# A change to a kernel

A Trainium2 kernel in Tile. Each change is traced through the code before it is run; then its result is given, and at the end why.

## The inputs

From the reference program:

~~~python
D_MODEL = 1024
BATCH = 1
SEQ = 512
DEPTH = 2
CHUNK = 64
POOL_WIDTH = D_MODEL // 2
POOL_WINDOWS = (2, 4, 8, 16)
N_POOL_GROUPS = len(POOL_WINDOWS)
POOL_GROUP = POOL_WIDTH // N_POOL_GROUPS
ATTN_WIDTH = D_MODEL - POOL_WIDTH
HEAD_DIM = 64
N_HEADS = ATTN_WIDTH // HEAD_DIM
ROPE_DIM = HEAD_DIM // 4
ROPE_THETA = 500000.0
IDX_HEADS = 8
IDX_DIM = 64
IDX_ROPE_DIM = IDX_DIM // 4
TOPK_MAX = 256
Q_BLOCK = 64
D_FF = 4 * D_MODEL
EPS = 1e-6
SPLITS = (POOL_WIDTH, ATTN_WIDTH, ATTN_WIDTH, ATTN_WIDTH, IDX_HEADS * IDX_DIM, IDX_DIM, IDX_HEADS)
IN_WIDTH = sum(SPLITS)
SPLIT_POINTS = tuple(int(v) for v in np.cumsum(SPLITS)[:-1])
kernel_name = "hymba_pool_dsa_sandwich_trunk"
_drawn_inputs = setup_inputs
def setup_inputs(seed: int = 0) -> dict:
    key = jax.random.key(seed)
    ks = jax.random.split(key, 12)
    f32 = jnp.float32
    def gain(k):
        return 1.0 + 0.02 * jax.random.normal(k, (DEPTH, D_MODEL), f32)
    x = jax.random.normal(ks[0], (BATCH, SEQ, D_MODEL), f32)
    positions = jnp.broadcast_to(jnp.arange(SEQ, dtype=jnp.int32)[None, :], (BATCH, SEQ)).astype(jnp.int32)
    return {
        "x": x,
        "positions": positions,
        "g_pre_mix": gain(ks[1]),
        "w_in": jax.random.normal(ks[2], (DEPTH, D_MODEL, IN_WIDTH), f32) * D_MODEL ** -0.5,
        "w_pool": jax.random.normal(ks[3], (DEPTH, N_POOL_GROUPS, POOL_GROUP, POOL_GROUP), f32) * POOL_GROUP ** -0.5,
        "pool_scale": 1.0 + 0.02 * jax.random.normal(ks[4], (DEPTH, POOL_WIDTH), f32),
        "w_out": jax.random.normal(ks[5], (DEPTH, D_MODEL, D_MODEL), f32) * D_MODEL ** -0.5,
        "g_post_mix": gain(ks[6]),
        "g_pre_ffn": gain(ks[7]),
        "w_ff1": jax.random.normal(ks[8], (DEPTH, D_MODEL, D_FF), f32) * D_MODEL ** -0.5,
        "w_ff2": jax.random.normal(ks[9], (DEPTH, D_FF, D_MODEL), f32) * D_FF ** -0.5,
        "g_post_ffn": gain(ks[10]),
    }
def setup_inputs(seed=0):
    import zlib
    import numpy as np
    out = dict(_drawn_inputs(seed))
    spreads = {}
    factors = {'pool_scale': 9.402,
     'g_pre_ffn': 2.922,
     'g_post_ffn': 9.391,
     'g_pre_mix': 2.849,
     'g_post_mix': 3.01}
    for name, (base, spread) in spreads.items():
        noise = np.random.default_rng([zlib.crc32(name.encode()), seed]).standard_normal(out[name].shape)
        drawn = base * np.exp(spread * noise) if base else spread * noise
        out[name] = __import__('jax').numpy.asarray(drawn.astype(out[name].dtype))
    for name, factor in factors.items():
        out[name] = (out[name] * factor).astype(out[name].dtype)
    return out
~~~

## The kernel

This version passes the check below. Parts that the changes do not touch are left out, as marked.

~~~python
import math
from contextlib import ExitStack
import numpy as np
import concourse.bass as bass
import concourse.tile as tile
from concourse import mybir
from concourse.masks import make_identity
from concourse._compat import with_exitstack
F32 = mybir.dt.float32
F32R = mybir.dt.float32r
I32 = mybir.dt.int32
AF = mybir.ActivationFunctionType
OP = mybir.AluOpType
P = 128
S = 512
NT = S // P
D = 1024
KC = D // P
# ... lines 19 to 23 left out
TOPK = 128
EPS = 1e-6
ROPE_THETA = 500000.0
WINDOWS = (2, 4, 8, 16)
IDX_W = 584
WMAX = 584
# ... lines 30 to 35 stand in the diff
def mod_2pi_pieces(value, bits, count):
    out, rest = [], value
    for _ in range(count):
        if rest == 0.0:
            out.append(0.0)
            continue
        e = math.floor(math.log2(abs(rest))) - bits + 1
        piece = round(rest / 2.0 ** e) * 2.0 ** e
        out.append(piece)
        rest -= piece
    return out
def two_pi_exact():
    from fractions import Fraction
    return 2 * Fraction(314159265358979323846264338327950288419716939937510, 10 ** 50)
def centred_pieces(power, bits, count):
    from fractions import Fraction
    tp = two_pi_exact()
    if power is None:
        rest = tp
    else:
        v = Fraction(2 ** power)
        rest = v - round(v / tp) * tp
    out = []
    for _ in range(count):
        f = abs(float(rest))
        e = math.floor(math.log2(f)) - bits + 1
        unit = Fraction(2) ** e
        piece = round(rest / unit) * unit
# ... lines 64 to 72 stand in the diff
        self.n_load = self.n_split = 0
        self.raw = {}
        self.split_engine = lambda i: "pool"
    def add(self, src, r0, nrows, c0, ncols):
        ids = []
        for r in range(r0, r0 + nrows, 2 * P):
            k = len(self.loads)
            n = min(2, (r0 + nrows - r) // P)
            self.loads.append((src, r, n, c0, ncols))
            for j in range(n):
                ids.append(len(self.chunks))
                self.chunks.append((k, j, ncols))
        return ids
    def start(self):
        for _ in range(NRAW):
            self._load()
        for _ in range(NWS):
            self._split()
    def _load(self):
        if self.n_load >= len(self.loads):
            return
        src, r, n, c0, ncols = self.loads[self.n_load]
# ... lines 95 to 108 stand in the diff
        raw = self.raw[k][:, j, :n]
# ... lines 110 to 117 stand in the diff
    def get(self, i):
        assert i < self.n_split, (i, self.n_split)
        return self.tiles[i]
    def done(self):
        self._split()
@with_exitstack
# ... lines 124 to 144 stand in the diff
        return t4p.tile([P, 1024], F32R, name=name, tag="t4")
# ... lines 146 to 161 stand in the diff
        p["idx"] = ws.add(w_in[l], 0, D, OFF_I, IDX_W)
        p["k"] = ws.add(w_in[l], 0, D, OFF_K, 512)
# ... lines 164 to 175 stand in the diff
                p["ff1", b] = ws.add(w_ff1[l], 0, D, 512 * b, 512)
            for hf in range(2):
                p["ff2", g, hf] = ws.add(w_ff2[l], 1024 * g, 1024, 512 * hf, 512)
        plan.append(p)
    gains = {}
# ... lines 181 to 187 stand in the diff
    identf = cst.tile([P, P], F32, name="identf")
    make_identity(nc, identf)
    ident = cst.tile([P, P], F32R, name="ident")
    dve.tensor_copy(ident, identf)
    neg_half = cst.tile([P, 1], F32, name="neg_half")
    pool.memset(neg_half, -0.5)
    recip = cst.tile([P, 16], F32, name="recip")
# ... lines 195 to 208 stand in the diff
        invt = cst.tile([P, 1, 8], F32, name="invt")
        for j in range(8):
            pool.memset(invt[:, 0, j:j + 1], float(inv[j]))
        shp = [P, NT, 8]
        buf = t4p.tile([P, 8, NT, 8], F32, name="ropebuf", tag="t4")
        ang, m1, m2, nn, tv, a2, a3, a4 = [buf[:, i] for i in range(8)]
        dve.tensor_tensor(ang, posf.to_broadcast(shp), invt.to_broadcast(shp), op=OP.mult)
        def nearest(dst, src, e):
            magic = 1.5 * 2.0 ** (23 + e)
            dve.tensor_scalar(dst, src, magic, None, op0=OP.add)
            dve.tensor_scalar(dst, dst, magic, None, op0=OP.subtract)
        def madd(acc, src, c):
            dve.scalar_tensor_tensor(acc, src, c, acc, op0=OP.mult, op1=OP.add)
        nearest(m1, ang, 21)
        dve.tensor_tensor(tv, ang, m1, op=OP.subtract)
        nearest(m2, tv, 11)
        dve.tensor_tensor(tv, tv, m2, op=OP.subtract)
        dve.tensor_scalar(m1, m1, 2.0 ** -21, None, op0=OP.mult)
        dve.tensor_scalar(m2, m2, 2.0 ** -11, None, op0=OP.mult)
# ... lines 228 to 232 left out
        dve.tensor_scalar(nn, tv, 1.0 / (2.0 * math.pi), None, op0=OP.mult)
# ... lines 234 to 241 left out
        dve.scalar_tensor_tensor(a3, a2, -1.0, a2, op0=OP.mult, op1=OP.max)
        dve.tensor_scalar(a4, a3, -1.0, math.pi / 2.0, op0=OP.mult, op1=OP.add)
        for hf in range(2):
            act.activation(sinT[:, :, 8 * hf:8 * hf + 8], a2, AF.Sin)
            act.activation(cosT[:, :, 8 * hf:8 * hf + 8], a4, AF.Sin)
    rope_tables()
    def rstd_of(parts):
        r = small(4, "rstd")
        if len(parts) == 2:
            dve.tensor_tensor(r[:, 0:1], parts[0], parts[1], op=OP.add)
# ... lines 252 to 254 left out
        dve.tensor_scalar(r[:, 1:2], s, 1.0 / D, EPS, op0=OP.mult, op1=OP.add)
        pool.tensor_tensor(r[:, 2:3], r[:, 1:2], neg_half, op=OP.pow)
        return r[:, 2:3]
    def pre_norm(t, gain):
        big = t8("h").bitcast(F32)
        h = big[:, 0:D]
        ss = small(1, "ss")
        act.activation(big[:, D:2 * D], xs[t], AF.Square, accum_out=ss)
        rs = rstd_of([ss])
        for hf in range(2):
            c = slice(512 * hf, 512 * hf + 512)
            dve.scalar_tensor_tensor(h[:, c], xs[t][:, c], rs, gain[:, c], op0=OP.mult, op1=OP.mult)
            ps = pm("hT")
            for j in range(4):
                pe.transpose(ps[:, j * P:(j + 1) * P], h[:, (4 * hf + j) * P:(4 * hf + j + 1) * P], identf)
            pv = ps.rearrange("p (a b) -> p a b", a=4)
            hi = A[:, 0, 4 * hf:4 * hf + 4, t * P:(t + 1) * P]
            act.activation(hi, pv, AF.Copy)
            dve.tensor_tensor(A[:, 1, 4 * hf:4 * hf + 4, t * P:(t + 1) * P], pv, hi.bitcast(F32),
                              op=OP.subtract)
    def post_norm(t, halves, gain):
        big = t8("pn").bitcast(F32)
        ss = small(2, "ss2")
        for hf in range(2):
            act.activation(big[:, 512 * hf:512 * hf + 512], halves[hf], AF.Square,
                           accum_out=ss[:, hf:hf + 1])
        rs = rstd_of([ss[:, 0:1], ss[:, 1:2]])
        for hf in range(2):
            c = slice(512 * hf, 512 * hf + 512)
            dve.scalar_tensor_tensor(big[:, c], halves[hf], rs, gain[:, c], op0=OP.mult, op1=OP.mult)
            dve.tensor_tensor(xs[t][:, c], xs[t][:, c], big[:, c], op=OP.add)
    PASSES = ((0, 0), (0, 1), (1, 0))
    def mm3(ps, lhs, rhs, first, last):
        for i, (a, b) in enumerate(PASSES):
            pe.matmul(ps, lhs(a), rhs(b), start=first and i == 0, stop=last and i == 2)
    def tok(t):
        return slice(t * P, (t + 1) * P)
    def rope(row, t, heads):
        v = row.rearrange("p (h d) -> p h d", d=HD)[:, :, 0:16]
        tmp = t2("rt")[:, :heads * 32].rearrange("p (a h d) -> p a h d", a=2, h=heads)
        shp = [P, heads, 16]
        dve.tensor_tensor(tmp[:, 0], v, cosT[:, t:t + 1, :].to_broadcast(shp), op=OP.mult)
        dve.tensor_tensor(tmp[:, 1], v, sinT[:, t:t + 1, :].to_broadcast(shp), op=OP.mult)
        dve.tensor_tensor(v[:, :, 0:8], tmp[:, 0, :, 0:8], tmp[:, 1, :, 8:16], op=OP.subtract)
        dve.tensor_tensor(v[:, :, 8:16], tmp[:, 0, :, 8:16], tmp[:, 1, :, 0:8], op=OP.add)
    def heads_stacked(dst_hl, row, heads):
        r = row.rearrange("p (h o d) -> p h o d", o=1, d=HD)
        act.activation(dst_hl[:, :, 0:1], r, AF.Copy)
        dve.tensor_tensor(dst_hl[:, :, 1:2], r, dst_hl[:, :, 0:1].bitcast(F32), op=OP.subtract)
    def heads_doubled(dst, row, heads):
        r = row.rearrange("p (h o d) -> p h o d", o=1, d=HD).to_broadcast([P, heads, 2, HD])
        act.activation(dst[:, 0], r, AF.Copy)
        dve.tensor_tensor(dst[:, 1], r, dst[:, 0].bitcast(F32), op=OP.subtract)
    def transposed(dst, srcs, eng):
        ps = pm("tr", F32R)
        n = len(srcs)
        for j, s_ in enumerate(srcs):
            pe.transpose(ps[:, j * P:(j + 1) * P], s_, ident)
        pv = ps[:, :n * P].rearrange("p (a b) -> p a b", a=n)
        if eng == "act":
            act.activation(dst, pv, AF.Copy)
        else:
            dve.tensor_copy(dst, pv)
    def fl(ap):
        return ap.rearrange("p a b -> p (a b)")
    for t in range(NT):
        pre_norm(t, gains["pre_mix", 0])
    for l in range(DEPTH):
# ... lines 323 to 332 stand in the diff
        work, iqS = {}, {}
        score = {}
        for t in range(NT):
            n = P * (t + 1)
            banks = [psg.tile([P, 512], F32, name="pi", tag="pg")[:, :292] for _ in range(2)]
            for kc in range(KC):
                w = ws.get(p["idx"][kc])
                for hf in range(2):
                    mm3(banks[hf], lambda a: A[:, a, kc, tok(t)],
                        lambda b: w[:, b, 292 * hf:292 * hf + 292], kc == 0, kc == KC - 1)
                if t == NT - 1:
                    ws.done()
            row = t2("irow")
            act.activation(row[:, 0:292], banks[0], AF.Copy)
            act.activation(row[:, 292:576], banks[1][:, 0:284], AF.Copy)
            iw = small(8, "iw")
            act.activation(iw, banks[1][:, 284:292], AF.Copy, scale=float(np.float32(8 ** -0.5)))
            rope(row[:, :576], t, 9)
            hl = t4("ihl")
            hs = hl[:, :].rearrange("p (h a d) -> p h a d", h=8, a=2)
            heads_stacked(hs, row[:, 0:512], 8)
            ikh = t4("ikh")[:, 0:256].rearrange("p (a h o d) -> p a h o d", a=2, h=1, o=2)
            heads_doubled(ikh, row[:, 512:576], 1)
            iq = t4("iqS").rearrange("p (h n) -> p h n", h=8)
            for g in range(2):
                transposed(iq[:, 4 * g:4 * g + 4], [hl[:, (4 * g + j) * P:(4 * g + j + 1) * P] for j in range(4)],
                           "act" if g else "dve")
            transposed(ikD[:, :, tok(t)], [ikh[:, a].rearrange("p h o d -> p (h o d)") for a in range(2)], "act")
# ... lines 361 to 367 stand in the diff
                act.activation(r, ps, AF.Relu, scale=0.125)
                if h == 0:
                    dve.tensor_scalar(acc, r, iw[:, 0:1], 0.0, op0=OP.mult, op1=OP.add)
                else:
                    dve.scalar_tensor_tensor(acc, r, iw[:, h:h + 1], acc, op0=OP.mult, op1=OP.add)
            pool.memset(acc[0:64, n - 64:n], NOT_ALLOWED)
        bias = {}
        def select(t):
            n = P * (t + 1)
            acc = score[t]
            b = wkp.tile([P, n], F32, name=f"bias{t}", tag=f"bias{t}")
            bias[t] = b
            if n > TOPK:
                m8 = small(8, "m8")
                for i in range(TOPK // 8):
                    src = acc if i == 0 else b
                    dve.max(m8, src)
                    dve.match_replace(b, m8, src, REPLACED)
                dve.tensor_scalar(b, b, 2.0 * NOT_ALLOWED, None, op0=OP.is_le)
            else:
                dve.tensor_scalar(b, acc, 0.9 * NOT_ALLOWED, None, op0=OP.is_gt)
            dve.scalar_tensor_tensor(b, acc, 0.0, b, op0=OP.mult, op1=OP.is_lt)
            dve.tensor_scalar(b, b, 1.0, MASKED, op0=OP.subtract, op1=OP.mult)
        def rows_block(ids, evac):
            banks = [pg() for _ in range(NT)]
            for kc in range(KC):
                w = ws.get(ids[kc])
                for t in range(NT):
                    mm3(banks[t], lambda a: A[:, a, kc, tok(t)], lambda b: w[:, b, :512],
                        kc == 0, kc == KC - 1)
                ws.done()
            for t in range(NT):
                evac(t, banks[t])
        def evac_k(t, ps):
            row = t2("krow")[:, :512]
            act.activation(row, ps, AF.Copy)
            rope(row, t, H)
            hl = t4("khl")
            heads_stacked(hl.rearrange("p (h a d) -> p h a d", h=8, a=2), row, 8)
            for g in range(2):
                transposed(kS[:, 4 * g:4 * g + 4, tok(t)],
                           [hl[:, (4 * g + j) * P:(4 * g + j + 1) * P] for j in range(4)],
                           "act" if g else "dve")
        def evac_q(t, ps):
# ... lines 412 to 419 stand in the diff
        def evac_v(t, ps):
# ... lines 421 to 474 stand in the diff
                    st = small(4, "st")
                    dve.tensor_tensor_reduce(s, ps, bias[t], 1.0, -3.0e38, OP.add, OP.max, st[:, 0:1])
                    dve.tensor_scalar(st[:, 1:2], st[:, 0:1], -0.125, None, op0=OP.mult)
                    act.activation(s, s, AF.Exp, scale=0.125, bias=st[:, 1:2], accum_out=st[:, 2:3])
                    dve.reciprocal(st[:, 3:4], st[:, 2:3])
                    dve.tensor_scalar(s, s, st[:, 3:4], None, op0=OP.mult)
                    pt = pm("pt")
                    for c in range(nk):
                        pe.transpose(pt[:, c * P:(c + 1) * P], s[:, c * P:(c + 1) * P], identf)
# ... lines 484 to 523 stand in the diff
        facc = None
        for g in range(4):
# ... lines 526 to 553 stand in the diff
                        w = ws.get(ids[kc])
                        for j in range(4):
                            mm3(banks[j], lambda a: w[:, a, j * P:(j + 1) * P], lambda b: A[:, b, kc, :],
                                kc == 0, kc == KC - 1)
                        ws.done()
                    for j in range(4):
                        evac_f(j, banks[j], slice(0, S))
            if facc is None:
                facc = c0p.tile([P, NT, D], F32, name="facc", tag="c0")
            for hf in range(2):
                ids = p["ff2", g, hf]
                cs = slice(512 * hf, 512 * hf + 512)
                banks = [pg() for _ in range(NT)]
                last = g == 3 and hf == 1
# ... lines 568 to 574 stand in the diff
                    ws.done()
                if last:
                    for t in range(NT):
                        for c in range(4, KC):
                            step(c, t)
                            if t == NT - 1:
                                ws.done()
                for t in range(NT):
                    if g == 0:
                        act.activation(facc[:, t, cs], banks[t], AF.Copy)
                    else:
                        dve.tensor_tensor(facc[:, t, cs], banks[t], facc[:, t, cs], op=OP.add)
        for t in range(NT):
            post_norm(t, [facc[:, t, 0:512], facc[:, t, 512:1024]], gains["post_ffn", l])
# ... lines 589 to 595 stand in the diff
    import concourse.bacc as bacc
    from concourse.bass_utils import run_bass_kernel_spmd
    nc = bacc.Bacc("TRN2", target_bir_lowering=False, num_devices=1, dynamic_dma_scratch_size=1024)
    arrays, args = {}, []
    for name in _INS:
        a = np.ascontiguousarray(inputs[name])
        arrays[f"in_{name}_dram"] = a
        args.append(nc.dram_tensor(f"in_{name}_dram", a.shape, mybir.dt.from_np(a.dtype),
                                   kind="ExternalInput").ap())
    args.append(nc.dram_tensor("out_0_dram", (1, S, D), F32, kind="ExternalOutput").ap())
    with tile.TileContext(nc) as tc:
        hymba_trunk(tc, *args)
    r = run_bass_kernel_spmd(nc, [arrays], core_ids=[0])
    return r.results[0]["out_0_dram"]
~~~

## The check

Each version is built for the chip and then run in the instruction-level simulator with its race detector on. The run must end, and the outputs must be finite and agree with the reference within bounds. A version can fail by a data race, a semaphore race, a deadlock, NaN or inf, wrong values, a read of memory that it has not written, or a refusal by the build. The simulator fills memory that was never written with NaN and refuses most reads of bytes that still belong to an earlier tile. Tile gives a tile its slot at its first write; tiles of one tag take their slots in the order in which the code first writes them, while other ready work may be reordered; a deadlock over slots is found when the kernel is built.

## Change 1, to the kernel above

~~~diff
--- before.py
+++ after.py
@@ -30,6 +30,7 @@
 OFF_POOL, OFF_Q, OFF_K, OFF_V, OFF_I = 0, 512, 1024, 1536, 2048
 NWS = 8
 NRAW = 2
+OUT_ORDER = (0, 1, 2, 3, 4, 5, 6, 7)
 REPLACED = -3.0e38
 NOT_ALLOWED = -1.0e38
 MASKED = 1.0e30
@@ -64,9 +65,188 @@
         out.append(float(piece))
         rest -= piece
     return out
+class Planner:
+    LATENCY = {("pe", "pe"): 0, ("pe", "act"): 197, ("pe", "dve"): 197,
+               ("act", "act"): 34, ("act", "dve"): 152, ("act", "pe"): 377, ("act", "pool"): 170,
+               ("dve", "dve"): 127, ("dve", "act"): 128, ("dve", "pe"): 362, ("dve", "pool"): 203,
+               ("pool", "pool"): 102, ("pool", "dve"): 74, ("pool", "act"): 100, ("pool", "pe"): 309}
+    DMA_LANDS = 1600
+    CELL = 64
+    def __init__(self, nc):
+        self.nc = nc
+        self.ops = []
+        self.writer, self.readers = {}, {}
+        self.rings, self.before, self.first = {}, {}, {}
+        self.touched = {}
+    def engine(self, name, real):
+        return _Recorder(self, name, real)
+    def new_tile(self, ring, bufs, ap):
+        tiles = self.rings.setdefault(ring, [])
+        name = ap.tensor.name
+        self.before[name] = (tiles[-bufs] if len(tiles) >= bufs else None, tiles[-1] if tiles else None)
+        self.touched[name] = []
+        tiles.append(name)
+    def cells(self, ap):
+        name = ap.tensor.name
+        if name not in self.touched:
+            return None, ()
+        dims = list(ap.ap)
+        step = dims[0][0]
+        start, off = divmod(ap.offset, step) if step else (0, ap.offset)
+        rows = dims[0][1]
+        halves = (0, 1) if rows > 64 else ((1,) if start >= 64 else (0,))
+        offs = [off]
+        for st, n in dims[1:-1]:
+            offs = [o + st * i for o in offs for i in (range(n) if st else (0,))]
+        st, n = dims[-1] if len(dims) > 1 else (1, 1)
+        width = 1 + abs(st) * (n - 1)
+        out = set()
+        for o in offs:
+            for c in range(o // self.CELL, (o + width - 1) // self.CELL + 1):
+                for h in halves:
+                    out.add((name, c, h))
+        return name, out
+    def record(self, engine, cost, fn, writes, reads):
+        i = len(self.ops)
+        deps, soft = set(), set()
+        names = set()
+        for ap in list(writes) + list(reads):
+            name, _ = self.cells(ap)
+            if name is None or name in names:
+                continue
+            names.add(name)
+            if not self.touched[name]:
+                old, prev = self.before[name]
+                if old is not None:
+                    deps.update(self.touched[old])
+                    self.touched[old] = None
+                if prev is not None and self.touched[prev]:
+                    soft.add(self.touched[prev][0])
+            assert self.touched[name] is not None, ("used after its slot went on", name)
+            self.touched[name].append(i)
+        for ap in reads:
+            for c in self.cells(ap)[1]:
+                if c in self.writer:
+                    deps.add(self.writer[c])
+                self.readers.setdefault(c, []).append(i)
+        for ap in writes:
+            for c in self.cells(ap)[1]:
+                if c in self.writer:
+                    deps.add(self.writer[c])
+                deps.update(self.readers.get(c, ()))
+                self.writer[c] = i
+                self.readers[c] = []
+        deps.discard(i)
+        self.ops.append((engine, cost, fn, deps, soft - deps))
+    def lag(self, a, b):
+        ea, eb = self.ops[a][0], self.ops[b][0]
+        if ea == "sp":
+            return self.DMA_LANDS
+        return self.LATENCY.get((ea, eb), 150)
+    def issue(self):
+        import heapq
+        ops = self.ops
+        n = len(ops)
+        succ = [[] for _ in range(n)]
+        missing = [0] * n
+        for i, (_, _, _, deps, soft) in enumerate(ops):
+            for d in deps:
+                succ[d].append((i, True))
+            for d in soft:
+                succ[d].append((i, False))
+            missing[i] = len(deps) + len(soft)
+        rank = [0.0] * n
+        for i in range(n - 1, -1, -1):
+            tail = 0.0
+            for j, hard in succ[i]:
+                tail = max(tail, rank[j] + (self.lag(i, j) if hard else -ops[i][1]))
+            rank[i] = ops[i][1] + tail
+        ready = [0.0] * n
+        free, waiting, able = {}, {}, {}
+        for e in {o[0] for o in ops}:
+            free[e], waiting[e], able[e] = 0.0, [], []
+        for i in range(n):
+            if not missing[i]:
+                heapq.heappush(waiting[ops[i][0]], (0.0, i))
+        left = n
+        while left:
+            best = None
+            for e in free:
+                if able[e]:
+                    t = free[e]
+                elif waiting[e]:
+                    t = max(free[e], waiting[e][0][0])
+                else:
+                    continue
+                if best is None or t < best[0]:
+                    best = (t, e)
+            t, e = best
+            while waiting[e] and waiting[e][0][0] <= t:
+                _, i = heapq.heappop(waiting[e])
+                heapq.heappush(able[e], (self.key(i, rank), i))
+            _, i = heapq.heappop(able[e])
+            end = t + ops[i][1]
+            free[e] = end
+            ops[i][2]()
+            left -= 1
+            for j, hard in succ[i]:
+                ready[j] = max(ready[j], end + self.lag(i, j) if hard else t)
+                missing[j] -= 1
+                if not missing[j]:
+                    heapq.heappush(waiting[ops[j][0]], (ready[j], j))
+        self.planned = max(free.values())
+    def key(self, i, rank):
+        return -rank[i]
+class _Ring:
+    def __init__(self, planner, pool, bufs):
+        self.planner, self.pool, self.bufs = planner, pool, bufs
+    def tile(self, shape, dtype, name, tag=None):
+        ap = self.pool.tile(shape, dtype, name=name, tag=tag or name)
+        self.planner.new_tile((id(self.pool), tag or name), self.bufs, ap)
+        return ap
+class _Recorder:
+    def __init__(self, planner, name, real):
+        self.planner, self.name, self.real = planner, name, real
+    def __getattr__(self, method):
+        def call(*args, **kw):
+            out = kw["out"] if "out" in kw else args[0]
+            writes = [out] + ([kw["accum_out"]] if kw.get("accum_out") is not None else [])
+            if method == "tensor_tensor_reduce":
+                writes.append(args[7])
+            reads = [a for k, a in list(enumerate(args))[1:] + list(kw.items())
+                     if isinstance(a, bass.AP) and k not in ("out", "accum_out") and all(a is not w for w in writes)]
+            self.planner.record(self.name, self.cost(method, args, kw, out, reads),
+                                lambda: getattr(self.real, method)(*args, **kw), writes, reads)
+        return call
+    def cost(self, method, args, kw, out, reads):
+        def free(ap):
+            return math.prod(c for _, c in list(ap.ap)[1:])
+        def psum(ap):
+            return ap.space == bass.MemoryType.PSUM
+        n = free(out)
+        scalars = sum(free(a) == 1 and n > 1 for a in reads)
+        if self.name == "pe":
+            if method == "transpose":
+                return 56 if args[1].dtype == F32R else 109
+            return max(n / 2.4 + 2.5, 107 if free(args[1]) > 64 else 56)
+        if self.name == "act":
+            accum = kw.get("accum_out") is not None
+            return (53 if any(psum(a) for a in reads[:1]) else 93) + n / 1.2 + 93 * (accum + scalars)
+        if self.name == "dve":
+            if method in ("max", "match_replace"):
+                return 70 + 1.04 * free(args[-1] if method == "max" else args[2])
+            fast = method in ("tensor_copy", "tensor_scalar") and not any(psum(a) for a in [out] + reads)
+            return 70 + (0.52 if fast else 1.04) * n + 60 * scalars
+        if self.name == "pool":
+            if method == "memset":
+                return 50
+            return (70 + 1.2 * n) if method == "tensor_scalar" else (464 if n == 1 else 50 + 2.3 * n)
+        nbytes = math.prod(c for _, c in out.ap) * 4
+        return max(450.0, nbytes / 360.0)
 class WeightStream:
-    def __init__(self, nc, raw_pool, ws_pool):
-        self.nc, self.raw_pool, self.ws_pool = nc, raw_pool, ws_pool
+    def __init__(self, engines, raw_pool, ws_pool):
+        self.act, self.dve, self.pool, self.sp = engines
+        self.raw_pool, self.ws_pool = raw_pool, ws_pool
         self.loads = []
         self.chunks = []
         self.tiles = []
@@ -95,14 +275,13 @@
         t = self.raw_pool.tile([P, 2, WMAX], F32, name="wraw")
         self.raw[self.n_load] = t
         self.n_load += 1
-        self.nc.sync.dma_start(
+        self.sp.dma_start(
             t[:, :n, :ncols],
             src[r:r + n * P, c0:c0 + ncols].rearrange("(c p) n -> p c n", p=P))
     def _split(self):
         i = self.n_split
         if i >= len(self.chunks):
             return
-        nc = self.nc
         k, j, n = self.chunks[i]
         while k >= self.n_load:
             self._load()
@@ -110,8 +289,8 @@
         w = self.ws_pool.tile([P, 2, WMAX], F32R, name="ws")
         self.tiles.append(w)
         self.n_split += 1
-        nc.scalar.activation(w[:, 0, :n], raw, AF.Copy)
-        eng = nc.vector if self.split_engine(i) == "dve" else nc.gpsimd
+        self.act.activation(w[:, 0, :n], raw, AF.Copy)
+        eng = self.dve if self.split_engine(i) == "dve" else self.pool
         eng.tensor_tensor(w[:, 1, :n], raw, w[:, 0, :n].bitcast(F32), op=OP.subtract)
         if j == self.loads[k][2] - 1:
             self._load()
@@ -124,21 +303,31 @@
 def hymba_trunk(ctx: ExitStack, tc: tile.TileContext, x, positions, g_pre_mix, w_in, w_pool,
                 pool_scale, w_out, g_post_mix, g_pre_ffn, w_ff1, w_ff2, g_post_ffn, out):
     nc = tc.nc
-    pe, act, dve, pool = nc.tensor, nc.scalar, nc.vector, nc.gpsimd
-    cst = ctx.enter_context(tc.tile_pool(name="cst", bufs=1))
-    c0p = ctx.enter_context(tc.tile_pool(name="c0p", bufs=1))
-    c1p = ctx.enter_context(tc.tile_pool(name="c1p", bufs=1))
-    c2p = ctx.enter_context(tc.tile_pool(name="c2p", bufs=1))
-    gp = ctx.enter_context(tc.tile_pool(name="gp", bufs=2))
-    rawp = ctx.enter_context(tc.tile_pool(name="rawp", bufs=NRAW))
-    wsp = ctx.enter_context(tc.tile_pool(name="wsp", bufs=NWS))
-    t8p = ctx.enter_context(tc.tile_pool(name="t8p", bufs=2))
-    t4p = ctx.enter_context(tc.tile_pool(name="t4p", bufs=4))
-    t2p = ctx.enter_context(tc.tile_pool(name="t2p", bufs=6))
-    wkp = ctx.enter_context(tc.tile_pool(name="wkp", bufs=1))
-    tiny = ctx.enter_context(tc.tile_pool(name="tiny", bufs=8))
-    psg = ctx.enter_context(tc.tile_pool(name="psg", bufs=4, space=bass.MemoryType.PSUM))
-    psm = ctx.enter_context(tc.tile_pool(name="psm", bufs=4, space=bass.MemoryType.PSUM))
+    planner = Planner(nc)
+    pe, act, dve, pool, sp = [planner.engine(n, e) for n, e in (
+        ("pe", nc.tensor), ("act", nc.scalar), ("dve", nc.vector), ("pool", nc.gpsimd), ("sp", nc.sync))]
+    ctx.enter_context(tc.manual_schedule())
+    ctx.enter_context(nc.allow_non_contiguous_dma("rows of four bytes: positions and scales"))
+    def ring(name, bufs, space=bass.MemoryType.SB):
+        return _Ring(planner, ctx.enter_context(tc.tile_pool(name=name, bufs=bufs, space=space)), bufs)
+    cst = ring("cst", 1)
+    c0p = ring("c0p", 1)
+    c1p = ring("c1p", 1)
+    c2a = ring("c2a", 1)
+    c2b = ring("c2b", 1)
+    gp = ring("gp", 2)
+    rawp = ring("rawp", NRAW)
+    wsp = ring("wsp", NWS)
+    t8p = ring("t8p", 2)
+    t4p = ring("t4p", 4)
+    mxp = ring("mxp", 1)
+    t2p = ring("t2p", 6)
+    wkp = ring("wkp", 1)
+    tiny = ring("tiny", 4)
+    psg = ring("psg", 4, space=bass.MemoryType.PSUM)
+    psm = ring("psm", 2, space=bass.MemoryType.PSUM)
+    pss = ring("pss", 1, space=bass.MemoryType.PSUM)
+    pso = ring("pso", 1, space=bass.MemoryType.PSUM)
     def t8(name):
         return t8p.tile([P, 2048], F32R, name=name, tag="t8")
     def t4(name):
@@ -146,16 +335,18 @@
     def t2(name):
         return t2p.tile([P, WMAX], F32, name=name, tag="t2")
     def small(n, name):
-        return tiny.tile([P, 8], F32, name=name, tag="tiny")[:, :n]
+        return tiny.tile([P, 8], F32, name=name, tag=name)[:, :n]
     def pg(name="pg"):
         return psg.tile([P, 512], F32, name=name, tag="pg")
     def pm(name="pm", dt=F32):
         return psm.tile([P, 512], dt, name=name, tag="pm")
+    def pq(i, name="pq"):
+        return (pso if i % 2 else pss).tile([P, 512], F32, name=name, tag="po" if i % 2 else "pq")
     xs = [cst.tile([P, D], F32, name=f"x{t}") for t in range(NT)]
     for t in range(NT):
-        nc.sync.dma_start(xs[t], x[0, t * P:(t + 1) * P, :])
+        sp.dma_start(xs[t], x[0, t * P:(t + 1) * P, :])
     A = cst.tile([P, 2, KC, S], F32R, name="A")
-    ws = WeightStream(nc, rawp, wsp)
+    ws = WeightStream((act, dve, pool, sp), rawp, wsp)
     plan = []
     for l in range(DEPTH):
         p = {}
@@ -164,12 +355,12 @@
         p["q"] = ws.add(w_in[l], 0, D, OFF_Q, 512)
         p["v"] = ws.add(w_in[l], 0, D, OFF_V, 512)
         p["pool"] = ws.add(w_in[l], 0, D, OFF_POOL, 512)
-        for pair in range(2):
+        for pair in (1, 0):
             ids = []
-            for r in range(0, D, 2 * P):
-                a = ws.add(w_out[l], r, 2 * P, 0, 512)
-                b = ws.add(w_out[l], r, 2 * P, 512, 512)
-                ids += [(a[0], b[0]), (a[1], b[1])]
+            for kc in OUT_ORDER[::2]:
+                a = ws.add(w_out[l], kc * P, 2 * P, 0, 512)
+                b = ws.add(w_out[l], kc * P, 2 * P, 512, 512)
+                ids += [(kc, a[0], b[0]), (kc + 1, a[1], b[1])]
             p["out", pair] = ids
         for g in range(4):
             for b in (2 * g, 2 * g + 1):
@@ -181,7 +372,7 @@
     def load_gain(key, src, l):
         gt = gp.tile([P, D], F32, name="gain", tag="gain")
         row = src[l:l + 1, :]
-        nc.sync.dma_start(gt, row.to_broadcast([P, D]))
+        sp.dma_start(gt, row.to_broadcast([P, D]))
         gains[key] = gt
     load_gain(("pre_mix", 0), g_pre_mix, 0)
     ws.start()
@@ -195,14 +386,12 @@
     for t in range(16):
         pool.memset(recip[:, t:t + 1], 1.0 / (t + 1))
     pscale = cst.tile([P, DEPTH, 4], F32, name="pscale")
-    with nc.allow_non_contiguous_dma("per-channel scales"):
-        nc.sync.dma_start(pscale, pool_scale.rearrange("l (g p) -> p l g", p=P))
+    sp.dma_start(pscale, pool_scale.rearrange("l (g p) -> p l g", p=P))
     cosT = cst.tile([P, NT, 16], F32, name="cosT")
     sinT = cst.tile([P, NT, 16], F32, name="sinT")
     def rope_tables():
         posi = cst.tile([P, NT], I32, name="posi")
-        with nc.allow_non_contiguous_dma("positions"):
-            nc.sync.dma_start(posi, positions.rearrange("o (t p) -> p (o t)", p=P))
+        sp.dma_start(posi, positions.rearrange("o (t p) -> p (o t)", p=P))
         posf = cst.tile([P, NT, 1], F32, name="posf")
         dve.tensor_copy(posf.rearrange("p t o -> p (t o)"), posi)
         inv = (np.float64(ROPE_THETA) ** (-np.arange(8) / 8.0)).astype(np.float32)
@@ -323,10 +512,10 @@
         p = plan[l]
         kS = c0p.tile([P, H, S], F32R, name="kS", tag="c0")
         ikD = c1p.tile([P, 2, S], F32R, name="ikD", tag="c1")
-        qrow = c2p.tile([P, NT, 512], F32, name="qrow", tag="c2")
+        qrow = c2a.tile([P, NT, 512], F32, name="qrow", tag="c2a")
         wp = cst.tile([P, 2, 4, P], F32R, name=f"wp{l}", tag="wp")
         wpr = t2("wpr")[:, :512]
-        nc.sync.dma_start(wpr.rearrange("p (g n) -> p g n", g=4), w_pool[l].rearrange("g p n -> p g n"))
+        sp.dma_start(wpr.rearrange("p (g n) -> p g n", g=4), w_pool[l].rearrange("g p n -> p g n"))
         act.activation(wp[:, 0], wpr.rearrange("p (g n) -> p g n", g=4), AF.Copy)
         pool.tensor_tensor(wp[:, 1], wpr.rearrange("p (g n) -> p g n", g=4), wp[:, 0].bitcast(F32),
                            op=OP.subtract)
@@ -361,7 +550,7 @@
             acc = wkp.tile([P, n], F32, name=f"sc{t}", tag=f"sc{t}")
             score[t] = acc
             for h in range(H):
-                ps = pm("lg")[:, :n]
+                ps = pq(h, "lg")[:, :n]
                 for a in range(2):
                     pe.matmul(ps, iq[:, h], ikD[:, a, :n], start=a == 0, stop=a == 1)
                 r = t2("relu")[:, :n]
@@ -412,8 +601,7 @@
             act.activation(qrow[:, t], ps, AF.Copy)
             rope(qrow[:, t], t, H)
         rows_block(p["k"], evac_k)
-        select(0)
-        select(1)
+        select(3)
         rows_block(p["q"], evac_q)
         select(2)
         vS = c1p.tile([P, 2, NT, 512], F32R, name="vS", tag="c1")
@@ -421,54 +609,29 @@
             act.activation(vS[:, 0, t], ps, AF.Copy)
             dve.tensor_tensor(vS[:, 1, t], ps, vS[:, 0, t].bitcast(F32), op=OP.subtract)
         rows_block(p["v"], evac_v)
-        select(3)
-        banks = [pg() for _ in range(4)]
-        for kc in range(KC):
-            w = ws.get(p["pool"][kc])
-            for g in range(4):
-                mm3(banks[g], lambda a: w[:, a, g * P:(g + 1) * P], lambda b: A[:, b, kc, :],
-                    kc == 0, kc == KC - 1)
-            ws.done()
-        for g in range(4):
-            win = WINDOWS[g]
-            u = t2("u")
-            pool.memset(u[:, 0:16], 0.0)
-            act.activation(u[:, 16:528], banks[g], AF.Copy)
-            cur, lag = u, 1
-            while lag < win:
-                lo = 16 - (win - 2 * lag)
-                nxt = t2("win")
-                pool.tensor_tensor(nxt[:, lo:528], cur[:, lo:528], cur[:, lo - lag:528 - lag], op=OP.add)
-                cur, lag = nxt, 2 * lag
-            d = t2("d")
-            dve.scalar_tensor_tensor(d[:, 0:512], cur[:, 16:528], 1.0 / win, u[:, 16:528],
-                                     op0=OP.mult, op1=OP.subtract)
-            e = small(8, "edge") if win <= 8 else t2("edge")
-            dve.tensor_tensor(e[:, :win - 1], cur[:, 16:16 + win - 1], recip[:, :win - 1], op=OP.mult)
-            dve.tensor_tensor(d[:, 0:win - 1], e[:, :win - 1], u[:, 16:16 + win - 1], op=OP.subtract)
-            dh = t4("dh").rearrange("p (a n) -> p a n", a=2)
-            act.activation(dh[:, 0], d[:, 0:512], AF.Copy)
-            pool.tensor_tensor(dh[:, 1], d[:, 0:512], dh[:, 0].bitcast(F32), op=OP.subtract)
-            ps = pm("mix")
-            mm3(ps, lambda a: wp[:, a, g, :], lambda b: dh[:, b, :], True, True)
-            sc = pscale[:, l, g:g + 1]
-            act.activation(A[:, 0, g, :], ps, AF.Copy, scale=sc)
-            dve.scalar_tensor_tensor(A[:, 1, g, :], ps, sc, A[:, 0, g, :].bitcast(F32),
-                                     op0=OP.mult, op1=OP.subtract)
+        select(1)
+        select(0)
+        early = c2b.tile([P, 2, 4, 2 * P], F32R, name="early", tag="c2b")
+        def mixed(a, c, t, rows=slice(0, P)):
+            if c >= 4 and t >= 2:
+                return early[rows, a, c - 4, tok(t - 2)]
+            return A[rows, a, c, tok(t)]
         def attention(t):
             nk = t + 1
             n = P * nk
-            qd = t8("qd").rearrange("p (a h n) -> p a h n", a=2, h=8)
-            heads_doubled(qd.rearrange("p a h (o d) -> p a h o d", o=2), qrow[:, t], 8)
-            qT = [t4("qT").rearrange("p (a h n) -> p a h n", a=2, h=4) for _ in range(2)]
+            qT = []
             for g in range(2):
+                qd = t4("qd").rearrange("p (a h n) -> p a h n", a=2, h=4)
+                heads_doubled(qd.rearrange("p a h (o d) -> p a h o d", o=2),
+                              qrow[:, t, 256 * g:256 * g + 256], 4)
+                qT.append(t4("qT").rearrange("p (a h n) -> p a h n", a=2, h=4))
                 for a in range(2):
-                    transposed(qT[g][:, a], [qd[:, a, 4 * g + j] for j in range(4)], "act" if a else "dve")
+                    transposed(qT[g][:, a], [qd[:, a, j] for j in range(4)], "act" if a else "dve")
             for hp in range(4):
                 pT = t8("pT").rearrange("p (a c b n) -> p a c b n", a=2, c=4, b=2)
                 for b in range(2):
                     h = 2 * hp + b
-                    ps = pm("s")[:, :n]
+                    ps = pq(0, "s")[:, :n]
                     for a in range(2):
                         pe.matmul(ps, qT[h // 4][:, a, h % 4], kS[:, h, :n], start=a == 0, stop=a == 1)
                     s = t2("s")[:, :n]
@@ -484,40 +647,79 @@
                     pv = pt[:, :n].rearrange("p (c n) -> p c n", c=nk)
                     act.activation(pT[:, 0, :nk, b], pv, AF.Copy)
                     dve.tensor_tensor(pT[:, 1, :nk, b], pv, pT[:, 0, :nk, b].bitcast(F32), op=OP.subtract)
-                po = pm("po")[:, :256]
+                po = pq(1, "po")[:, :256]
                 for c in range(nk):
                     mm3(po, lambda a: vS[:, a, c, hp * P:(hp + 1) * P], lambda b: fl(pT[:, b, c]),
                         c == 0, c == nk - 1)
                 for b in range(2):
                     rs = slice(64 * b, 64 * b + 64)
                     src = po[rs, b * P:(b + 1) * P]
-                    hi = A[rs, 0, 4 + hp, tok(t)]
+                    hi = mixed(0, 4 + hp, t, rs)
                     act.activation(hi, src, AF.Copy)
-                    dve.tensor_tensor(A[rs, 1, 4 + hp, tok(t)], src, hi.bitcast(F32), op=OP.subtract)
+                    dve.tensor_tensor(mixed(1, 4 + hp, t, rs), src, hi.bitcast(F32), op=OP.subtract)
+        mix_engine = dve
+        def pooling_mixer():
+            for g in range(4):
+                win = WINDOWS[g]
+                bank = pg("pool")
+                for kc in range(KC):
+                    w = ws.get(p["pool"][kc])
+                    mm3(bank, lambda a: w[:, a, g * P:(g + 1) * P], lambda b: A[:, b, kc, :],
+                        kc == 0, kc == KC - 1)
+                    if g == 3:
+                        ws.done()
+                mx = mxp.tile([P, 3, 544], F32, name="mx", tag="mx")
+                u, spare = mx[:, 0], [mx[:, 1], mx[:, 2]]
+                pool.memset(u[:, 0:16], 0.0)
+                act.activation(u[:, 16:528], bank, AF.Copy)
+                cur, lag = u, 1
+                while lag < win:
+                    lo = 16 - (win - 2 * lag)
+                    nxt = spare.pop(0)
+                    if cur is not u:
+                        spare.append(cur)
+                    mix_engine.tensor_tensor(nxt[:, lo:528], cur[:, lo:528], cur[:, lo - lag:528 - lag], op=OP.add)
+                    cur, lag = nxt, 2 * lag
+                d = spare[0]
+                dve.scalar_tensor_tensor(d[:, 0:512], cur[:, 16:528], 1.0 / win, u[:, 16:528],
+                                         op0=OP.mult, op1=OP.subtract)
+                e = u[:, 528:544]
+                dve.tensor_tensor(e[:, :win - 1], cur[:, 16:16 + win - 1], recip[:, :win - 1], op=OP.mult)
+                dve.tensor_tensor(d[:, 0:win - 1], e[:, :win - 1], u[:, 16:16 + win - 1], op=OP.subtract)
+                dh = mxp.tile([P, 2, 512], F32R, name="dh", tag="dh")
+                act.activation(dh[:, 0], d[:, 0:512], AF.Copy)
+                pool.tensor_tensor(dh[:, 1], d[:, 0:512], dh[:, 0].bitcast(F32), op=OP.subtract)
+                ps = pg("mix")
+                mm3(ps, lambda a: wp[:, a, g, :], lambda b: dh[:, b], True, True)
+                sc = pscale[:, l, g:g + 1]
+                act.activation(A[:, 0, g, :], ps, AF.Copy, scale=sc)
+                dve.scalar_tensor_tensor(A[:, 1, g, :], ps, sc, A[:, 0, g, :].bitcast(F32),
+                                         op0=OP.mult, op1=OP.subtract)
         load_gain(("post_mix", l), g_post_mix, l)
         load_gain(("pre_ffn", l), g_pre_ffn, l)
         def out_pair(pair):
             ids = p["out", pair]
             tt = (2 * pair, 2 * pair + 1)
             banks = [[pg() for _ in range(2)] for _ in tt]
-            for kc in range(KC):
+            for n, (kc, *halves) in enumerate(ids):
                 for i, t in enumerate(tt):
                     for hf in range(2):
-                        w = ws.get(ids[kc][hf])
-                        mm3(banks[i][hf], lambda a: A[:, a, kc, tok(t)], lambda b: w[:, b, :512],
-                            kc == 0, kc == KC - 1)
-                if kc % 2 == 1:
+                        w = ws.get(halves[hf])
+                        mm3(banks[i][hf], lambda a: mixed(a, kc, t), lambda b: w[:, b, :512],
+                            n == 0, n == KC - 1)
+                if n % 2 == 1:
                     for _ in range(4):
                         ws.done()
             for i, t in enumerate(tt):
                 post_norm(t, banks[i], gains["post_mix", l])
                 pre_norm(t, gains["pre_ffn", l])
+        attention(3)
+        pooling_mixer()
+        attention(2)
+        attention(1)
         attention(0)
-        attention(1)
+        out_pair(1)
         out_pair(0)
-        attention(2)
-        attention(3)
-        out_pair(1)
         load_gain(("post_ffn", l), g_post_ffn, l)
         if l + 1 < DEPTH:
             load_gain(("pre_mix", l + 1), g_pre_mix, l + 1)
@@ -526,28 +728,31 @@
             f1 = []
             for bi in range(2):
                 blk = 2 * g + bi
-                f = (c1p if bi == 0 else c2p).tile([P, 2, 4, S], F32R, name="f1", tag="c1" if bi == 0 else "c2")
+                if bi == 0:
+                    f = [c2a.tile([P, 4, S], F32R, name="f1h", tag="c2a"), c2b.tile([P, 4, S], F32R, name="f1l", tag="c2b")]
+                else:
+                    f = c1p.tile([P, 2, 4, S], F32R, name="f1", tag="c1")
+                    f = [f[:, 0], f[:, 1]]
                 f1.append(f)
                 ids = p["ff1", blk]
                 def evac_f(j, ps, cols):
                     r = t2("fr")[:, :ps.shape[1]]
                     act.activation(r, ps, AF.Relu)
                     dve.tensor_tensor(r, r, r, op=OP.mult)
-                    act.activation(f[:, 0, j, cols], r, AF.Copy)
-                    pool.tensor_tensor(f[:, 1, j, cols], r, f[:, 0, j, cols].bitcast(F32), op=OP.subtract)
+                    act.activation(f[0][:, j, cols], r, AF.Copy)
+                    pool.tensor_tensor(f[1][:, j, cols], r, f[0][:, j, cols].bitcast(F32), op=OP.subtract)
                 if blk == 0:
-                    for tp in range(2):
+                    for tp in (1, 0):
                         cols = slice(256 * tp, 256 * tp + 256)
-                        banks = [pm("pf") for _ in range(4)]
-                        for kc in range(KC):
-                            w = ws.get(ids[kc])
-                            for j in range(4):
-                                mm3(banks[j][:, :256], lambda a: w[:, a, j * P:(j + 1) * P],
+                        for j in range(4):
+                            bank = pq(j, "pf")[:, :256]
+                            for kc in range(KC):
+                                w = ws.get(ids[kc])
+                                mm3(bank, lambda a: w[:, a, j * P:(j + 1) * P],
                                     lambda b: A[:, b, kc, cols], kc == 0, kc == KC - 1)
-                            if tp == 1:
-                                ws.done()
-                        for j in range(4):
-                            evac_f(j, banks[j][:, :256], cols)
+                                if tp == 0 and j == 3:
+                                    ws.done()
+                            evac_f(j, bank, cols)
                 else:
                     banks = [pg() for _ in range(4)]
                     for kc in range(KC):
@@ -568,7 +773,7 @@
                 def step(c, t):
                     w = ws.get(ids[c])
                     f = f1[c // 4]
-                    mm3(banks[t], lambda a: f[:, a, c % 4, tok(t)], lambda b: w[:, b, :512], c == 0, c == KC - 1)
+                    mm3(banks[t], lambda a: f[a][:, c % 4, tok(t)], lambda b: w[:, b, :512], c == 0, c == KC - 1)
                 for c in range(4 if last else KC):
                     for t in range(NT):
                         step(c, t)
@@ -589,7 +794,8 @@
             if l + 1 < DEPTH:
                 pre_norm(t, gains["pre_mix", l + 1])
             else:
-                nc.sync.dma_start(out[0, tok(t), :], xs[t])
+                sp.dma_start(out[0, tok(t), :], xs[t])
+    planner.issue()
 _INS = ["x", "positions", "g_pre_mix", "w_in", "w_pool", "pool_scale", "w_out", "g_post_mix",
         "g_pre_ffn", "w_ff1", "w_ff2", "g_post_ffn"]
 def kernel(**inputs):
~~~

### Trace

1. Hunks in order.
- `OUT_ORDER` is added.
- `Planner`, `_Ring` and `_Recorder` are added. Engine calls are recorded with dependencies by 64-element cells, then issued in a planned order.
- `WeightStream` takes recorders instead of `nc`.
- Pools: c2 becomes c2a and c2b. mxp, pss and pso are new, with bufs 1. psm goes from 4 to 2, and tiny goes to 4 per name.
- DMAs go through `sp`, and w_out is streamed pair 1 first.
- Index logits move to `pq`, and selects are reordered 3, 2, 1, 0.
- `early` (c2b) holds attention output for tokens 2 and 3. qd is split into two t4 tiles.
- The pooling mixer works one group at a time.
- Order is now attention 3, pooling, attention 2, 1, 0, then out_pair 1, 0.
- FFN block 0 uses c2a/c2b tiles and `pq` banks. `planner.issue()` ends the kernel.

2. PSUM count. psg 4, psm 2, pss 1, pso 1 give 8 banks, and each tile is 512 fp32, which is 2 KiB. The Trainium skill's PSUM page gives 8 banks of 2 KiB, so this fits exactly.

3. Are reads and writes recorded fully? `activation(..., accum_out=...)` adds its accumulator to writes. `tensor_tensor_reduce` adds `args[7]`, which is `st[:, 0:1]`. In `match_replace(b, m8, src, ...)` with `src is b`, b is dropped from reads but stays a write, so it depends on the cell's last writer and its readers. `scale=sc` and `bias=st[...]` are keyword APs and count as reads. The lambda closes over that call's own `args`. This closes.

4. Weight order. The v block's eight `done()` calls leave the eight pool chunks split. The mixer reads all eight for g = 0, 1, 2 and calls `done()` only at g = 3, after each chunk's final use. Out: each two n read a0, a1, b0, b1, then four `done()`. Pair 1 comes first in both plan and use. FFN block 0 calls `done()` at tp = 0, j = 3 only. The assertion in `get` holds, and raw tile k is split before load k+2 is recorded.

5. `early` data. `attention(3)` and `attention(2)` write `early[rows, a, c-4, tok(t-2)]`, 64 rows at a time. `out_pair(1)` reads the same map for kc 4..7. The pooling mixer still needs the old A[:, :, 4:8] for every token, so tokens 2 and 3 must not overwrite it beforehand, and they go to `early`. Attention 1 and 0 write A after the mixer's reads, ordered by cell readers. The values are right.

6. Mixer buffers. At win = 16: u to spare0, spare0 to spare1, spare1 to spare0, spare0 to spare1. A free spare always remains for d. `e = u[:, 528:544]` is 16 wide and receives at most 15. lo for lag 1 is 2, and `cur[:, 1:527]` lies in the memset or copied part. Sound.

7. Ring order. `record` adds the hard edges to the old tile and the soft edge to the previous tile only under `if not self.touched[name]`, thus only for the first recorded toucher. Later touchers get just `self.touched[name].append(i)`. Can a later toucher be issued before the first? It can if its cells are disjoint and no data path joins them.

8. Large tiles against that question. kS in layer 1 replaces facc. The k banks follow the last index bank by the soft chain, and that bank reads A of token 3, hence comes after `post_norm(3)`. ikD for t = 1 needs the second t = 1 index bank, which replaces the last ff2 bank. vS follows the q and k banks, and the krow/rt tiles follow every relu tile in t2. f1h follows attention(0) through pss and pso. These close transitively.

9. The small PSUM tiles. In `transposed`, `pe.transpose(ps[:, j * P:(j + 1) * P], s_, ident)` writes 128 columns, i.e. cells 2j and 2j+1. For j = 1, 2, 3 they share no cell with j = 0. Only j = 0 carries the edge to the evacuation of the psm tile two earlier. The others depend on their source and `ident` alone.

10. Does the plan let them run early? Take the start of an attention block with idle engines, in the planner's ns. ACT hi of qd0 runs 0 to 520; qd1 hi is held by the soft edge in `t4` until the first toucher of the qT tile between them is issued. DVE lo of qd0 starts at 520+152 = 672 and ends near 1275. PE transposes of qd0 hi (psm tile N) start at 520+377 = 897 and end near 1121, so their DVE evacuation is ready at 1121+197 = 1318. At 1275 DVE does not have the evacuation ready. `issue` never idles for a later, better op, so DVE takes any other op that is ready, and the evacuation waits behind it.

11. In general psm tile N+2 is on the same slot as N with two buffers. Where its source is ready by then, its j = 1, 2, 3 are ready and j = 0 is held. There PE can issue those three before N's evacuation. The first write of N+2 then precedes N's last reader in issued order, and if N+1 holds the other slot, no slot is free. Then N+2's slot waits for a release that comes later in issued order, and PE work behind that transpose may itself be needed for it.

12. Is a mask present? PE backlog from other ready matmuls can delay j = 1 past N's evacuation in one block. The pattern can occur in index heads, and in k heads and `pt` with c ≥ 1 while DVE is loaded by selects, in each layer, so every instance must escape. The exact order of the whole plan cannot be formed by hand.

13. Weighing. Data flow, weight order and the PSUM total hold. The exposed spot is the missing edge from later touchers to a tile's first toucher, met in psm with only two slots. It is likely rather than certain, and its form would be a slot that cannot be released, found when the kernel is built.

Verdict before the run: it deadlocks (chance of passing: 42 in 100).

### Result

The version deadlocked.

~~~text
DeadlockException: Deadlock detected!
Tile wraw_441 (needed by I-3460, InstDMACopy from kernel.py::219) is waiting for a slot of tag 'wraw' (without tag= or offset=, a tile's tag is its name) of pool 'rawp' (bufs=2); all of that tag's slots are held by wraw_368, wraw_371.
Tile tr_329 (needed by I-2988, InstMatmult from kernel.py::219) is waiting for a slot of tag 'pm' of pool 'psm' (bufs=2); all of that tag's slots are held by tr_324, tr_325.
If the tiles on a line above must be live at the same time, raise bufs= for their tag or give some of them another tag.
  line 812, in kernel: with tile.TileContext(nc) as tc:
~~~

## Trying a fix

Steps 7, 9 and 11 found it: `tr_329` asks for a third `pm` slot while `tr_324` and `tr_325` hold both; the `wraw_441` line likely follows. Every later toucher needs a soft edge to its tile's first toucher, in `record`. The repair also mends `pooling_mixer`, which overwrites its own input.

~~~diff
--- before.py
+++ after.py
@@ -123,4 +123,6 @@
                 if prev is not None and self.touched[prev]:
                     soft.add(self.touched[prev][0])
+            else:
+                soft.add(self.touched[name][0])
             assert self.touched[name] is not None, ("used after its slot went on", name)
             self.touched[name].append(i)
@@ -660,7 +662,8 @@
         mix_engine = dve
         def pooling_mixer():
+            banks = []
             for g in range(4):
-                win = WINDOWS[g]
                 bank = pg("pool")
+                banks.append(bank)
                 for kc in range(KC):
                     w = ws.get(p["pool"][kc])
@@ -669,4 +672,7 @@
                     if g == 3:
                         ws.done()
+            for g in range(4):
+                win = WINDOWS[g]
+                bank = banks[g]
                 mx = mxp.tile([P, 3, 544], F32, name="mx", tag="mx")
                 u, spare = mx[:, 0], [mx[:, 1], mx[:, 2]]
~~~

The first toucher now leads its tile in issued order, after every use of the slot's old tile; all edges point backward, so no cycle arises. Hidden second fault: group 0 writes `A[:, 0, 0, :]` before groups 1 to 3 read it as input. Four projections now finish first, in the four `pg` banks; each `mix` takes the bank its group has just evacuated. Left-out lines and the simulator's further checks remain the risk. Chance of passing: 85 in 100.

The patched version passed the check.

The run confirms that both hunks together pass, but the patched version was not run on a chip. It does not separate them: neither hunk was run alone, and the need for the mixer hunk follows from the code. The patch cures the fault for the check. It gives up disjoint pieces going ahead of a tile's first toucher, and the mixer holding one projection bank at a time: all four `psg` banks are now taken together.

## Why change 1 failed

The deciding rule is the check's own: a tile gets its slot at its first write in the issued order, so whichever toucher is issued first must carry the slot edges. Before the change no `Planner` issued the calls. Tile received them in the order of the code and, without `manual_schedule`, ordered them itself: it may reorder other ready work, but it keeps the first writes to the tiles of one tag in the order of the code.

The mixer has a second rule: a result may overwrite its input only after that input's last read. Each group's projection reads all eight chunks of `A`, while its result goes to `A[:, 0, g, :]` and `A[:, 1, g, :]`. In the code before the change, all four projections come before the first of these writes. The change put the write of group 0 ahead of the reads of groups 1 to 3, and `record` faithfully keeps that order. The deadlock ended the build before any value was compared, so no run shows the wrong values.

On a chip. The build stops while the instructions are being ordered, so no program exists and nothing reaches a chip.

The trace in hindsight. The verdict was right. Step 7 decided it, with step 9 naming the tile class, the `tr` tiles of `psm`.

Step 5 ends with "The values are right" and step 13 says that data flow holds. Both go too far: step 5 asks when tokens 2 and 3 may overwrite chunks 4 to 7, but not when the mixer itself overwrites chunks 0 to 3. Step 6 checks the buffers of `mx` and stops there.

Step 8 says that the large tiles "close transitively"; its chains are argued and no run tests them alone, since the patched version puts the later touchers of every tile after its first one. Steps 10 and 11 rest on a stretch of the plan taken out of its context. They argue that the inversion is possible, and neither they nor the run show an instance of it at the start of attention. Step 12 left open whether every instance escapes; the result settles that not all did. Step 4 checked the `wraw` ring only for recorded order.

To carry over. When a change adds its own instruction scheduler over ring-allocated tiles, check that every toucher of a tile, not only the first recorded one, is ordered after the slot's release, especially where several writes fill disjoint parts of one tile. When it also splits a loop by groups, check that no group's result overwrites what a later group still reads.
